# A change to a kernel

A Trainium2 kernel in Tile. Each change is traced through the code before it is run; then its result is given, and at the end why.

## The inputs

From the reference program:

~~~python
D_MODEL = 1024
BATCH = 1
SEQ = 512
DEPTH = 2
S5_WIDTH = D_MODEL // 2
S5_GROUP = 16
S5_GROUPS = S5_WIDTH // S5_GROUP
S5_STATE = 64
FOX_HEAD_DIM = 64
FOX_HEADS = (D_MODEL - S5_WIDTH) // FOX_HEAD_DIM
FOX_WIDTH = FOX_HEADS * FOX_HEAD_DIM
Q_BLOCK = 128
EVEN_IN = S5_WIDTH + 3 * FOX_WIDTH + FOX_HEADS
EVEN_MIX = S5_WIDTH + FOX_WIDTH
POOL_WIDTH = D_MODEL // 2
POOL_WINDOWS = (2, 4, 8, 16)
POOL_GROUPS = len(POOL_WINDOWS)
POOL_GROUP_DIM = POOL_WIDTH // POOL_GROUPS
SGU_WIDTH = D_MODEL // 2
SGU_GROUPS = 4
SGU_GROUP_DIM = SGU_WIDTH // SGU_GROUPS
CHUNK = 128
ODD_IN = POOL_WIDTH + 2 * SGU_WIDTH
ODD_MIX = POOL_WIDTH + SGU_WIDTH
D_FF = 4 * D_MODEL
N_EVEN = (DEPTH + 1) // 2
N_ODD = DEPTH // 2
EPS = 1e-6
kernel_name = 'hybrid_s5_fox_pool_sgu'
_first_inputs = setup_inputs
_narrow_inputs = setup_inputs
~~~

The reference program's inputs, by name, type and shape:

~~~text
x: float32 [1, 512, 1024]
mix_pre_g: float32 [2, 1024]
mix_post_g: float32 [2, 1024]
mlp_pre_g: float32 [2, 1024]
mlp_post_g: float32 [2, 1024]
w_in_even: float32 [1, 1024, 2056]
s5_lam_re: float32 [1, 32, 64]
s5_lam_im: float32 [1, 32, 64]
s5_log_dt: float32 [1, 32]
s5_b_re: float32 [1, 32, 64, 16]
s5_b_im: float32 [1, 32, 64, 16]
s5_c_re: float32 [1, 32, 16, 64]
s5_c_im: float32 [1, 32, 16, 64]
s5_d: float32 [1, 512]
s5_w_glu: float32 [1, 512, 512]
fox_b_f: float32 [1, 8]
w_out_even: float32 [1, 1024, 1024]
w_in_odd: float32 [1, 1024, 1536]
pool_w: float32 [1, 4, 128, 128]
pool_scale: float32 [1, 512]
sgu_ln_g: float32 [1, 512]
sgu_ln_b: float32 [1, 512]
sgu_w_s: float32 [1, 4, 128, 128]
sgu_b_s: float32 [1, 4, 128]
w_out_odd: float32 [1, 1024, 1024]
mlp_w1: float32 [2, 1024, 4096]
mlp_w2: float32 [2, 4096, 1024]
~~~

## The kernel

This version passes the check below. Parts that the changes do not touch are left out, as marked.

~~~python
import math
from contextlib import ExitStack
import concourse.bass as bass
import concourse.tile as tile
from concourse import mybir
from concourse._compat import with_exitstack
F32 = mybir.dt.float32
F32R = mybir.dt.float32r
BF16 = mybir.dt.bfloat16
I32 = mybir.dt.int32
AF = mybir.ActivationFunctionType
ALU = mybir.AluOpType
AX = mybir.AxisListType
PSUM = bass.MemoryType.PSUM
# ... lines 15 to 23 left out
LEAD_O = (1, 0)
LEAD_M = (4, 0)
FIRST = (4, 3)
RESERVE = 2
RES_G = 5
# ... lines 29 to 55 stand in the diff
def constants(np):
    c = np.zeros((128, C_END), np.float32)
    p = np.arange(128)
    eye = np.eye(128, dtype=np.float32)
    c[:, C_ID:C_ID + 128] = eye
# ... lines 61 to 78 left out
    for g, w in enumerate(WINDOWS):
        c[:, C_INV + 16 * g:C_INV + 16 * g + 16] = 1.0 / np.minimum(np.arange(16) + 1.0, w)
    return c
class View:
# ... lines 83 to 88 left out
    def rearrange(self, *a, **k):
        return self._next("rearrange", *a, **k)
    def unsqueeze(self, axis):
        return self._next("unsqueeze", axis)
    def to_broadcast(self, shape):
        return self._next("to_broadcast", shape)
# ... lines 95 to 102 left out
    def shape(self):
# ... lines 104 to 107 left out
    def region(self):
        dims = self.sh.ap
        p0, c0 = divmod(self.sh.offset, self.t.cols)
# ... lines 111 to 120 left out
class Lazy:
    def __init__(self, make, cols, dt, handle, room=None, bank=False):
        self.make, self.cols, self.dt, self.room, self.bank = make, cols, dt, room, bank
# ... lines 124 to 127 left out
        self.last, self.early = None, False
# ... lines 129 to 135 left out
class Program:
    LAT = {
        "PE": {"PE": 0, "ACT": 197, "DVE": 197, "POOL": 224, "SP": 197},
        "ACT": {"PE": 240, "ACT": 153, "DVE": 142, "POOL": 61, "SP": 142},
        "DVE": {"PE": 230, "ACT": 128, "DVE": 127, "POOL": 155, "SP": 128},
        "POOL": {"PE": 224, "ACT": 75, "DVE": 60, "POOL": 97, "SP": 100},
        "SP": {"PE": 0, "ACT": 0, "DVE": 0, "POOL": 0, "SP": 0},
    }
    def __init__(self, engines):
# ... lines 145 to 147 left out
        self.phase = 0
        self.first = 0
        self.hold = None
    def record(self, eng, name, args, kw):
        op = Op()
        op.eng, op.fn, op.args, op.kw, op.name = eng, getattr(self.engines[eng], name), args, kw, name
        op.prio = len(self.ops) + self.shift
        op.boost = self.boost
        op.phase = self.phase
        op.preds, op.succs, op.tiles, op.banks = {}, [], [], []
        outs, ins = [], []
        for k, v in list(enumerate(args)) + list(kw.items()):
# ... lines 160 to 166 stand in the diff
                cols *= x
            passes = 2 if name == "transpose" else 4 if ins[0].dtype == F32 and ins[0].t.dt != BF16 else 1
            op.work = cols * passes * ins[0].shape[0] / 128
            p0 = outs[0].region()[0]
            op.half = (p0, p0 + outs[0].shape[0]) if ins[0].shape[0] == 128 else (0, 128)
            op.narrow = name == "matmul" and ins[0].dtype == F32 and outs[0].shape[0] <= 64
            op.turn = name == "transpose"
        for v in ins:
            self.touch(op, v, False)
        for v in outs:
            self.touch(op, v, True)
        op.preds.pop(id(op), None)
        if self.hold is not None and self.hold.eng == eng:
            op.preds[id(self.hold)] = self.hold
        self.ops.append(op)
    def touch(self, op, v, write):
        t = v.t
        p0, p1, bits = v.region()
        def clash(e):
            return e[1] < p1 and p0 < e[2] and e[3] & bits
# ... lines 187 to 189 left out
        if write:
            if t.bank and op.eng == "PE":
                if t.last is not None:
                    op.preds[id(t.last)] = t.last
                t.last = op
# ... lines 195 to 197 left out
            for lst in (t.writes, t.reads):
                lst[:] = [e for e in lst if not (p0 <= e[1] and e[2] <= p1 and e[3] & ~bits == 0)]
            t.writes.append((op, p0, p1, bits))
        else:
            t.reads.append((op, p0, p1, bits))
        if t.room is not None and t not in op.tiles:
            t.ops.append(op)
            op.tiles.append(t)
            if t.bank:
                op.banks.append(t)
    @staticmethod
    def cost(eng, name, outs, ins, args, kw):
        def free(v):
            n = 1
            for x in v.shape[1:]:
                n *= x
            return n
        n = max([free(v) for v in outs[:1] + ins if v.shape[0] > 1 or len(ins) < 2] or [1])
        psum = any(v.t.bank for v in ins)
        if eng == "PE":
            out = outs[0]
# ... lines 219 to 221 left out
            if ins[0].dtype == F32 and ins[0].t.dt != BF16:
                half = out.shape[0] <= 64 and ins[0].shape[0] <= 64
                return max(80, cols * 1.08) if half else cols * 1.7
            if ins[0].t.dt == BF16:
                return max(40, cols / 2.4 + 3)
            if out.shape[0] <= 64:
                return max(53, cols / 2.4 + 13)
# ... lines 229 to 235 stand in the diff
            if name == "tensor_tensor_scan":
                return 2.1 * n + 67
            fast = name in ("tensor_copy", "tensor_scalar") and not psum
# ... lines 239 to 252 stand in the diff
            src = ins[0].ap if ins and not isinstance(ins[0], View) else args[1].ap
            row = src[-1][1] * 4 if src[-1][0] == 1 else 4
            return v.shape[0] * free(v) * 4 / min(270.0, 0.36 * row)
        return 1600
    def issue(self):
        import heapq
        ops = self.ops
        for n, o in enumerate(ops):
# ... lines 261 to 264 left out
        for o in reversed(ops):
            o.rank = o.ns + max((s_.rank + self.LAT[o.eng][s_.eng] for s_ in o.succs), default=0.0)
        at = 0.0
        for o in ops:
            o.due = at
            if o.eng == "PE":
                at += o.ns
        for o in reversed(ops):
            own = o.due if o.eng == "PE" or not o.succs else math.inf
            o.due = min([own] + [s_.due - self.LAT[o.eng][s_.eng] - o.ns for s_ in o.succs])
        for o in ops:
            if o.eng != "SP":
                o.prio = (1 - DUE) * (o.prio * (1 - RANK) * UNIT - RANK * o.rank) + DUE * o.due - 1e3 * o.boost
                if o.banks and o.eng != "PE":
                    o.prio -= 1e3 * PBOOST
            for t in o.tiles:
                if t.pos is None:
# ... lines 282 to 285 left out
                    if t.bank:
                        t.needs = set(id(p) for u in t.ops if u.eng == "PE" for p in u.preds.values() if p.num < o.num)
# ... lines 288 to 296 left out
        dma = port = 0.0
        now = 0.0
# ... lines 299 to 304 left out
        def may(o):
            for t in o.tiles:
                if t.state == 0:
# ... lines 308 to 312 left out
                    if wake > now:
# ... lines 314 to 317 left out
        while len(order) < total:
            moved = True
            while moved:
                moved = False
                for e in self.engines:
                    if clock[e] > now:
                        continue
                    pick, best = None, None
                    for o in avail[e]:
                        if o.ready <= now and o.wake <= now and not (e == "SP" and head and o is not head[0]):
                            wake = 0.0
                            for t in o.banks:
                                for e2, end in t.used.items():
                                    if e2 != e:
                                        wake = max(wake, end + self.LAT[e2][e])
                            if wake > now:
# ... lines 334 to 337 left out
                            if e == "PE" and o.banks and o.banks[0].state == 1:
                                key -= STICKY * 1e3
                            if e == "PE" and o.narrow != narrow:
                                key += MODE * 1e3
# ... lines 342 to 346 left out
                    avail[e].remove(o)
                    if o in head:
                        head.remove(o)
                    o.start = now
# ... lines 351 to 357 stand in the diff
                            window += 1
                        ns = o.ns
                        if o.narrow != narrow:
                            ns, narrow = ns + 125, o.narrow
# ... lines 362 to 369 left out
                        clock[e] = o.end = now + ns * slow
                    elif o.port:
                        clock[e] = o.end = port = max(now, port) + o.ns
                    else:
                        clock[e] = o.end = now + o.ns
# ... lines 375 to 380 left out
                    for t in o.banks:
                        t.used[e] = max(t.used.get(e, 0.0), o.end)
                    order.append(o)
                    moved = True
                    heapq.heappush(events, (o.end, len(order), o))
                    heapq.heappush(events, (clock[e], len(order) + 0.5, None))
                    for s_ in o.succs:
                        s_.ready = max(s_.ready, o.end + self.LAT[e][s_.eng])
                        s_.left -= 1
                        if not s_.left:
                            avail[s_.eng].append(s_)
                            heapq.heappush(events, (s_.ready, len(order) + 0.25, None))
# ... lines 393 to 396 left out
            now = max(now, events[0][0])
# ... lines 398 to 407 left out
class Room:
# ... lines 409 to 413 left out
    def start(self):
# ... lines 415 to 418 left out
        for t in self.users:
            t.fin = bisect.bisect_right(firsts, t.ops[-1].num)
            first = t.ops[0].num
# ... lines 422 to 446 left out
        self.prog, self.eng = prog, eng
# ... lines 448 to 463 left out
    def alloc(self, cols, dt=F32):
        b = self.try_alloc(cols, dt)
        if b is None:
            raise MemoryError(f"{cols} columns, free {self.idle}")
        return b
# ... lines 469 to 474 left out
    def r(self, lo=0, n=None, p=slice(None)):
        v = self.t.view[p, lo:self.cols if n is None else lo + n]
        return v if self.dt == F32 else v.bitcast(self.dt)
    def f(self, lo=0, n=None, p=slice(None)):
        v = self.t.view[p, lo:self.cols if n is None else lo + n]
        return v if self.dt == F32 else View(v.t, v.sh, v.chain + (("bitcast", (F32,), {}),))
    def free(self):
        assert self.live
        self.s.idle[self.size] += 1
        self.live = False
@with_exitstack
def tile_trunk(ctx: ExitStack, tc: tile.TileContext, x, mix_pre_g, mix_post_g, mlp_pre_g, mlp_post_g,
# ... lines 487 to 489 left out
    prog = Program({"PE": nc.tensor, "ACT": nc.scalar, "DVE": nc.vector, "POOL": nc.gpsimd, "SP": nc.sync})
    PE, A, V, G, SP = (Engine(prog, e) for e in prog.engines)
    pool = ctx.enter_context(tc.tile_pool(name="sb", bufs=1))
    pp = ctx.enter_context(tc.tile_pool(name="ps", bufs=1, space=PSUM))
# ... lines 494 to 498 left out
    alloc = arena.alloc
# ... lines 500 to 514 left out
    ident = ct[:, C_ID:C_ID + 128]
    HALF = (slice(0, 64), slice(64, 128))
    def bank(early=False):
# ... lines 518 to 521 left out
        V.tensor_tensor(o, a, b, op=op)
    def add(o, a, b):
        tt(o, a, b, ALU.add)
    def sub(o, a, b):
        tt(o, a, b, ALU.subtract)
    def mul(o, a, b):
        tt(o, a, b, ALU.mult)
    def ts(o, a, s1, op0, s2=None, op1=None):
# ... lines 530 to 534 left out
        V.scalar_tensor_tensor(o, a, s, b, op0=op0, op1=op1)
    def act(o, a, f, **k):
        A.activation(o, a, f, **k)
    def transpose(o, a, rows=128):
        PE.transpose(o, a, ident[:rows, :rows])
    def boosted(label):
        kept = prog.boost
        prog.boost = BOOST.get(label, kept)
        return kept
    def split(src, hi, lo, scale=None):
# ... lines 545 to 551 left out
        PE.matmul(ps, L[0], R[0], start=first, stop=False)
        PE.matmul(ps, L[0], R[1], start=False, stop=False)
        PE.matmul(ps, L[1], R[0], start=False, stop=last)
    def gelu2(o, src, tmp):
        k = math.sqrt(2.0 / math.pi)
        act(tmp, src, AF.Square, scale=math.sqrt(0.044715 * k))
# ... lines 558 to 560 left out
    class W:
        def __init__(self, src, shape):
# ... lines 563 to 568 left out
            raw = arena.alloc(n)
            kept = boosted(f"W{prog.phase}")
# ... lines 571 to 574 left out
        def at(self, a, lo=0, n=None):
# ... lines 576 to 578 left out
        def free(self):
            for b in self.b:
                b.free()
    class Raw:
        def __init__(self, src, shape):
# ... lines 584 to 587 left out
            kept = boosted(f"W{prog.phase}")
# ... lines 589 to 603 left out
    def plan_mlp(l):
        p = []
        for q in range(4):
            first = FIRST[l] if q == 0 else 0
# ... lines 608 to 624 left out
    def make(src, shape, kind=W):
# ... lines 626 to 643 left out
    X = []
# ... lines 645 to 652 left out
        def at(self, k, lo=0, n=SEQ, step=1):
# ... lines 654 to 659 left out
        def free(self):
            for p in self.b:
                for b in p:
                    b.free()
# ... lines 664 to 672 left out
    def norm_T(i, gpre, hT):
# ... lines 674 to 680 left out
        else:
            parts = sm(2)
# ... lines 683 to 695 left out
    def boundary(i, ps, yp, gpost, gpre, hT):
# ... lines 697 to 705 left out
        else:
            parts = sm(len(ps))
# ... lines 708 to 727 left out
    def block_T(ws, hT, t0=0, n=SEQ, ps=None):
        ps = bank() if ps is None else ps
# ... lines 730 to 732 left out
    def tail(acc, src, first, last, ws, post, label):
        arena.reserve = RESERVE
        prefetch(4)
        for i in range(NT):
# ... lines 737 to 746 left out
            kept = boosted(f"{label}{prog.phase}{i}")
# ... lines 748 to 758 left out
        for L, part in ((hi, 0), (hi, 1), (lo, 0)):
# ... lines 760 to 779 left out
    def mlp(hT, post, before):
        yp = []
        for q in range(4):
            forms, half = [], []
            def finish(ps):
                kept = boosted(f"F{prog.phase}")
# ... lines 786 to 798 left out
                if not even:
                    b, c = half
                    a11, s1, a12, a21 = (b.f(256 * n, 256) for n in range(4))
                    a22, s2, s3, s4 = (c.f(256 * n, 256) for n in range(4))
# ... lines 803 to 806 left out
                    E, F, M = alloc_r(1024), alloc_r(512), [alloc_r(1024) for _ in range(2)]
# ... lines 808 to 816 left out
            first = FIRST[prog.phase // 2] if q == 0 else 0
# ... lines 818 to 844 left out
    A11, S1, A12, A22, S2, S3, S4 = (0, 0), (0, 1), (1, 0), (2, 0), (2, 1), (2, 2), (2, 3)
    class Seven:
        def __init__(self, forms, yp, fresh):
            self.forms, self.yp, self.fresh = forms, yp, fresh
            self.X, self.Z, self.Y = ([bank(True) for _ in range(2)] for _ in range(3))
            self.raw, self.second = [], []
        def mult(self, bank_, p, which, a, w, first=False):
            k, n = which
# ... lines 853 to 855 left out
            ps = bank_[a]
            PE.matmul(ps, lh, w[0], start=first, stop=False, skip_group_check=True)
            PE.matmul(ps, lh, w[1], start=False, stop=False, skip_group_check=True)
            PE.matmul(ps, ll, w[0], start=False, stop=p == 3, skip_group_check=True)
        def part(self, src):
            hl = alloc_r(1024)
            split(src, hl.r(0, 512), hl.r(512, 512))
            return hl, (hl.r(0, 512), hl.r(512, 512))
        def one(self, src, bank_, p, which):
            hl, w = self.part(src)
            for a in range(2):
                self.mult(bank_, p, which, a, w, p == 0)
# ... lines 868 to 871 left out
        def begin(self, p):
            r0, r1 = take().b, take().b
            self.raw.append((r0, r1))
            t = alloc(512)
            kept = boosted(f"T{prog.phase}")
            sub(t.f(), r0.f(512, 512), r0.f(0, 512))
            sub(r0.f(512, 512), r1.f(512, 512), r0.f(512, 512))
            prog.boost = kept
            self.one(r0.f(0, 512), self.X, p, A11)
            self.one(t.f(), self.Z, p, S1)
            t.free()
            self.drop(p, 0)
            if p == 3:
                if self.fresh:
                    self.yp += [alloc(DM) for _ in range(NT)]
# ... lines 887 to 894 stand in the diff
            else:
                add(y, bank_[a], y)
            prog.boost = kept
        def corner(self, p):
            r0, r1 = self.raw[p]
            self.one(r1.f(0, 512), self.Y, p, A12)
            self.drop(p, 1)
            if p == 3:
                for c in range(2):
                    self.collect(1, 0, self.Y, c)
        def middle(self, p):
            r0, r1 = self.raw[p]
            kept = boosted(f"T{prog.phase}")
            add(r0.f(0, 512), r0.f(0, 512), r0.f(512, 512))
            sub(r1.f(0, 512), r1.f(0, 512), r0.f(0, 512))
            prog.boost = kept
            H, L = alloc_r(1024), alloc_r(1024)
            split(r0.f(), H.r(), L.r())
            r0.free()
            return H, L
        def end(self):
            X, Z = self.X, self.Z
# ... lines 917 to 919 left out
            second, third = [], []
            for p in range(4):
                H, L = self.middle(p)
                second.append((H, L))
                for a in range(2):
                    self.mult(X, p, S2, a, (H.r(0, 512), L.r(0, 512)))
            for a in range(2):
                self.collect(1, 1, X, a, True)
            for p, (H, L) in enumerate(second):
                for a in range(2):
                    self.mult(X, p, S3, a, (H.r(512, 512), L.r(512, 512)))
                H.free()
                L.free()
            for a in range(2):
                self.collect(0, 1, X, a)
            for p in range(4):
                r1 = self.raw[p][1]
                H, L = alloc_r(1024), alloc_r(1024)
                split(r1.f(), H.r(), L.r())
                r1.free()
                third.append((H, L))
                for a in range(2):
                    self.mult(X, p, A22, a, (H.r(0, 512), L.r(0, 512)))
            for a in range(2):
                self.collect(0, 0, X, a, True)
            for p, (H, L) in enumerate(third):
                for a in range(2):
                    self.mult(Z, p, S4, a, (H.r(512, 512), L.r(512, 512)))
                H.free()
                L.free()
                self.drop(p, 2)
            for a in range(2):
                self.collect(1, 1, Z, a)
            arena.reserve = 0
            depth[0] = DEPTH
        def tail(self, post, before):
# ... lines 956 to 981 stand in the diff
                                    b.free()
# ... lines 983 to 995 stand in the diff
            arena.reserve = 0
            depth[0] = DEPTH
    def token_block(ps, i, ws, lhs):
        for k in range(KD):
            mm3(ps, lhs(k, i), ws[k // 2].at(k % 2), k == 0, k == KD - 1)
    def token_major(ws, lhs, finish):
        for i in range(NT):
            ps = bank()
            token_block(ps, i, ws, lhs)
            finish(i, ps)
    def load_x():
        X[:] = [alloc(DM) for _ in range(NT)]
        for i in range(NT):
            SP.dma_start(X[i].f(), x[0, 128 * i:128 * i + 128, :])
# ... lines 1010 to 1012 left out
    X[:] = [alloc(DM) for _ in range(NT)]
    lam = alloc(256)
    ldt2 = alloc(16)
    def load_x0(i):
        SP.dma_start(X[i].f(), x[0, 128 * i:128 * i + 128, :])
    idle = fixed(512, BF16, "idle")
    V.memset(idle, 0.0)
    ps = bank()
    for _ in range(NWARM):
# ... lines 1022 to 1025 left out
    for j in range(2):
        SP.dma_start(X[0].f(512 * j, 512), x[0, 0:128, 512 * j:512 * j + 512])
# ... lines 1028 to 1030 left out
    for _ in range(3):
# ... lines 1032 to 1037 left out
    prog.first = len(prog.ops)
# ... lines 1039 to 1049 left out
    prog.boost = BOOST.get("S5D", 0.0)
    ps = bank()
# ... lines 1052 to 1129 left out
    def square_phase(re, im):
# ... lines 1131 to 1133 left out
        sub(nr_, nr_, u_)
# ... lines 1135 to 1137 left out
    prog.boost = BOOST.get("N", 0.0)
    V.tensor_copy(identb, ident)
    V.tensor_copy(maskb, ct[:, C_MASK:C_MASK + 128])
# ... lines 1141 to 1143 left out
    for o, src in ((0, b_re), (256, b_im)):
# ... lines 1145 to 1147 left out
    for o, src in ((0, c_re), (256, c_im)):
# ... lines 1149 to 1151 left out
    SP.dma_start(dbc.f(0, 512, HALF[0]), s5_d[0].partition_broadcast(64))
    vtok = [alloc(1024) for _ in range(NT // 2)]
    for i in range(NT):
        norm_T(i, g_pre, hT)
        X[i].free()
        ps = bank(True)
        token_block(ps, i, wv, lambda k, i: hT.at(k, 128 * i, 128))
        act(vtok[i // 2].f(512 * (i % 2), 512), ps, AF.Copy)
    for w in wv:
        w.free()
    prog.hold = [o for o in prog.ops if o.eng == "POOL"][-1]
    U, Vst, Tb, O = [], [], [], [[], []]
    def bc16(a):
        return a.unsqueeze(2).to_broadcast([128, 16, 16])
# ... lines 1166 to 1175 stand in the diff
        U.extend(alloc(1024) for _ in range(2))
        for q in range(4):
            ps = bank()
            for k in range(4):
                transpose(ps[:, 128 * k:128 * k + 128], Uc[q // 2].f(512 * (q % 2) + 128 * k, 128))
            act(U[q // 2].f(512 * (q % 2), 512), ps, AF.Copy)
        for b in Uc:
            b.free()
    Z, Cb, Cd = [], [], []
    def step_z():
        Z.extend(alloc(1024) for _ in range(2))
        Zr, Zi = (b.f().rearrange("p (r s h) -> p r s h", r=16, s=4) for b in Z)
        tz = alloc(256)
        tz3 = tz.f().rearrange("p (r h) -> p r h", r=16)
        def cmul(o_r, o_i, a_r, a_i, b_r, b_i):
            mul(o_r, b_r, a_r)
            mul(tz3, b_i, a_i)
            sub(o_r, o_r, tz3)
# ... lines 1194 to 1197 left out
        cmul(Zr[:, :, 3], Zi[:, :, 3], bc16(qr), bc16(qi), b3r, b3i)
        for s in (2, 1, 0):
            cmul(Zr[:, :, s], Zi[:, :, s], bc16(ar), bc16(ai), Zr[:, :, s + 1], Zi[:, :, s + 1])
        bt.free()
        Vst.extend(alloc(1024) for _ in range(2))
# ... lines 1203 to 1212 stand in the diff
        Cb.extend(alloc(256) for _ in range(2))
        Cd.extend(alloc(512) for _ in range(2))
        for n, (cb, cd, o) in enumerate(zip(Cb, Cd, (0, 256))):
            G.memset(cd.f(), 0.0)
            ps = bank()
# ... lines 1218 to 1220 left out
            for g, H in enumerate(HALF):
                act(cb.f(0, 256, H).rearrange("p (r h) -> p r h", r=16), src[:, :, g], AF.Copy, scale=-1.0 if n else 1.0)
                act(cd.f(0, 512, H).rearrange("p (r g h) -> p r g h", g=2, h=16)[:, :, g],
                    cb.f(0, 256, H).rearrange("p (r h) -> p r h", r=16), AF.Copy)
        craw.free()
    def step_t():
        low = HALF[0]
        ps = bank()
        for r in range(16):
            for n in range(2):
                PE.matmul(ps[low, 32 * r:32 * r + 32], Z[n].f(64 * r, 64), Cd[n].f(32 * r, 32), start=n == 0, stop=n == 1)
        d3 = dbc.f(0, 512, low).rearrange("p (r h) -> p r h", h=16)
        mul(d3, d3, ct[low, C_DIAG:C_DIAG + 16].unsqueeze(1).to_broadcast([64, 32, 16]))
        add(dbc.f(0, 512, low), ps[low], dbc.f(0, 512, low))
        for b in Z + Cd:
            b.free()
# ... lines 1237 to 1243 stand in the diff
                o = C_IPAD + 16 * (3 - 2 * q - m_)
# ... lines 1245 to 1253 stand in the diff
        tz3 = tz.f().rearrange("p (r h) -> p r h", r=16)
        for n in range(2):
            O[n].extend(alloc(1024) for _ in range(2))
        for n in range(2):
            for b in O[n]:
                G.memset(b.f(), 0.0)
        prev, last = [b.f().rearrange("p (r h) -> p r h", r=16) for b in Cb], []
        for t in range(4):
# ... lines 1262 to 1268 left out
            sub(o_n, o_n, tz3)
            for n, o in enumerate((o_r, o_n)):
                for k in range(2):
                    v = O[n][k].f().rearrange("p (r g t h) -> p r g t h", r=8, g=2, t=4)
                    for g, H in enumerate(HALF):
                        act(v[H, :, g, t], o[H, 8 * k:8 * k + 8], AF.Copy)
            for b in last:
                b.free()
            last, prev = new, [o_r, o_n]
        for b in last + [tz]:
            b.free()
    Ebuf = []
    def step_e():
        for n in range(2):
            Ebuf.append([alloc(1024) for _ in range(2)])
        first = alloc(1024)
        tab = [first.f(272 * m, 272).rearrange("p (r c) -> p r c", r=16) for m in range(2)]
        et = alloc(512)
        def powers(re, im, rows_, n, m):
            t = et.f(0, rows_ * m).rearrange("p (r c) -> p r c", r=rows_)
            b_r, b_i = (v[:, :, n:n + 1].to_broadcast([128, rows_, m]) for v in (re, im))
# ... lines 1290 to 1303 left out
        for q in range(2):
            E = [Ebuf[n][q].f().rearrange("p (r c) -> p r c", r=8) for n in range(2)]
# ... lines 1306 to 1313 left out
    def step_f():
# ... lines 1315 to 1332 left out
        ps = bank()
# ... lines 1334 to 1344 left out
        add(f3(z), f3(z), bfb.f().unsqueeze(1).to_broadcast([128, 4, 8]))
# ... lines 1346 to 1348 left out
        V.reciprocal(p, p)
# ... lines 1350 to 1357 left out
        V.tensor_copy(rep4.rearrange("p (i j) -> p i j", j=4), z.unsqueeze(2).to_broadcast([128, 32, 4]))
        V.tensor_copy(rep16.rearrange("p (i c r) -> p i c r", i=4, c=4),
                      rep4.rearrange("p (i r) -> p i r", i=4).unsqueeze(2).to_broadcast([128, 4, 4, 32]))
        bfb.free()
        tri = alloc(512)
        act(tri.f(0, 128), ct[:, C_TRIL:C_TRIL + 128], AF.Copy)
        G.memset(tri.f(128, 384), 1.0)
        fps = bank()
# ... lines 1366 to 1375 left out
        ts(ft.f(), F_hi.bitcast(F32), mc(3), ALU.mult, mc(2), ALU.add)
        stt(fmov.r(), F_lo.bitcast(F32), mc(4), ft.f(), ALU.mult, ALU.add)
        ft.free()
        Fs.free()
    prog.boost = BOOST.get("R", 0.0)
# ... lines 1381 to 1429 stand in the diff
            b.free()
        tps = bank()
        for t in range(4):
            transpose(tps[:, 128 * t:128 * t + 128], yc.f(128 * t, 128))
        yt, tmp, g2 = (alloc(512) for _ in range(3))
        act(yt.f().rearrange("p (c t) -> p t c", t=4), tps.rearrange("p (t c) -> p t c", t=4), AF.Copy)
# ... lines 1436 to 1450 left out
    def attention(hp, Q1, K1, Q2, K2):
        av = bank()
# ... lines 1453 to 1456 left out
        for blocks, where, groups, (q0, q1) in PHASES:
            prs = [{}, {}]
            sbanks = [[bank() for _ in range(1 + max(w[0] for w in where.values()))] for _ in range(2)]
            for i in blocks:
# ... lines 1461 to 1468 left out
                for hb in range(2):
                    nm, ssum, rs = sm(1), sm(1), sm(1)
                    V.tensor_reduce(nm, pss[hb], axis=AX.X, op=ALU.max, negate=True)
                    pr = alloc(nk)
# ... lines 1473 to 1538 left out
        prog.boost = BOOST.get(step, BOOST.get(kind, 0.0))
# ... lines 1540 to 1568 left out
    prog.boost = 0.0
# ... lines 1570 to 1573 left out
    for m_ in range(4):
        ps = bank()
        for k in range(4):
            hl = y1[k][1]
            L = wg[k // 2].at(k % 2, 128 * m_, 128)
            mm3(ps, L, (hl.r(0, 512), hl.r(512, 512)), k == 0, k == 3)
        t = alloc(512)
        act(t.f(), ps, AF.Tanh, scale=0.5)
# ... lines 1582 to 1599 left out
    prog.phase = 1
# ... lines 1601 to 1613 left out
    prog.phase = 2
# ... lines 1615 to 1622 left out
    ps = bank()
# ... lines 1624 to 1627 left out
    ps = bank()
# ... lines 1629 to 1661 left out
    for g, win in enumerate(WINDOWS):
        w = getw()
        ps = block_T(w.at, hT)
        w.free()
        xc, s0, s1 = bufs
        act(xc.f(PAD, 512), ps, AF.Copy)
        src, k = xc, 1
# ... lines 1669 to 1684 left out
        ps = bank()
# ... lines 1686 to 1688 left out
        split(ps, o.r(0, 512), o.r(512, 512), scale=pscale[:, g:g + 1])
# ... lines 1690 to 1693 left out
    for g in range(4):
# ... lines 1695 to 1700 left out
        for i in range(NT):
            L = tuple(vln[i].r(o + 128 * g, 128) for o in (0, 512))
# ... lines 1703 to 1714 left out
    prog.phase = 3
# ... lines 1716 to 1742 left out
~~~

## The check

Each version is built for the chip and then run in the instruction-level simulator with its race detector on. The run must end, and the outputs must be finite and agree with the reference within bounds. A version can fail by a data race, a semaphore race, a deadlock, NaN or inf, wrong values, a read of memory that it has not written, or a refusal by the build. The simulator fills memory that was never written with NaN and refuses most reads of bytes that still belong to an earlier tile. Tile gives a tile its slot at its first write; tiles of one tag take their slots in the order in which the code first writes them, while other ready work may be reordered; a deadlock over slots is found when the kernel is built.

## Change 1, to the kernel above

~~~diff
--- before.py
+++ after.py
@@ -29,27 +29,27 @@
 DEPTH_B = 4
 AFTER = ("", "", "b0", "", "b1", "", "b2", "c0 c1 c2 b3 c3")
 DEPTH = 5
-LOOKS = {0: (202, 21, 10), 1: (186, 29, 7), 2: (48, 11, 15), 3: (36, 8, 6)}
+LOOKS = {0: (68, 26, 16), 1: (225, 71, 15), 2: (16, 24, 6), 3: (33, 19, 7)}
 HAMT = 3060
 POOLF = 1
 NWARM = 16
-RANK = 0.55
+RANK = 0.5000000000000001
 DUE = 0.0
 ORDER = "f z c q0 a0 u e o q1 t s0 a1 s1 q2 a2 s2 q3 a3 s3".split()
 ACTI = [3]
-PBOOST = 3
-STICKY = 7
-MODE = 10
+PBOOST = 0
+STICKY = 2
+MODE = 9
 STRICT = 1
 LOOK = 200
 LOOKB = 25
 LOOKSP = 10
 BOOST = {
-    "q1": -20, "q3": -5, "q0": 120, "u": -5, "S5D": -20, "s0": 40, "t": 5, "z": -25, "q2": -25, "a0": 85, "a1": 10,
-    "o": -15, "s1": 0, "c": 0, "f": 35, "M10": 70, "M11": 70, "M12": 55, "M13": 20, "O30": 50, "O11": 55, "W2": -45,
-    "M30": 5, "M31": 15, "M32": 65, "M33": 80, "O10": 30, "O32": 0, "O33": 60, "O31": 60, "W1": 10, "O12": 35,
-    "O13": 25, "a3": 15, "s3": -5, "F3": 30, "F1": 70, "e": 0, "s2": 5, "W3": -10, "T1": -15, "Y3": -5, "T3": -5,
-    "R": -5, "Y1": -15, "N": 5,
+    "q1": -75, "q3": -15, "q0": 110, "u": -5, "S5D": 5, "s0": 15, "t": 15, "z": -10, "q2": -60, "a0": 15, "a1": 5,
+    "o": -125, "s1": 20, "c": -20, "f": 0, "M10": 5, "M11": 95, "M12": 90, "M13": 40, "O30": 5, "O11": 65, "W2": 0,
+    "M30": 50, "M31": 20, "M32": 70, "M33": 40, "O10": 10, "O32": 50, "O33": 55, "O31": 80, "W1": 5, "O12": 40,
+    "O13": 5, "a3": 5, "s3": 0, "F3": 45, "F1": 90, "e": 15, "s2": -10, "W3": -30, "T1": 15, "Y3": 25, "T3": 0,
+    "R": 90, "Y1": -60, "N": 15,
 }
 C_ID, C_SEL, C_MASK, C_TRIL, C_IPAD, C_DIAG, C_MISC, C_INV = 0, 128, 256, 384, 512, 736, 752, 768
 C_END = 832
@@ -160,7 +160,7 @@
             if isinstance(v, View):
                 (outs if k in (0, "out", "accum_out") else ins).append(v)
         op.ns = self.cost(eng, name, outs, ins, args, kw)
-        op.port = eng in ("DVE", "POOL") and name == "tensor_tensor" and not any(v.t.bank for v in ins)
+        op.port = (eng == "DVE" and name == "tensor_tensor" and not any(v.t.bank for v in ins)) or (eng == "POOL" and ins != [])
         if eng == "PE":
             cols = 1
             for x in outs[0].shape[1:]:
@@ -229,7 +229,7 @@
             return max(107, cols / 2.4 + 15)
         if eng == "ACT":
             ptr = sum(isinstance(kw.get(k), View) for k in ("bias", "scale", "accum_out"))
-            return 0.833 * n + (67 if psum else 93) + 90 * ptr
+            return 0.833 * n + (83 if psum else 93) + 90 * ptr + 105 * (outs[0].shape[0] < 128)
         if eng == "DVE":
             if name == "reciprocal":
                 return 6.3 * n + 60
@@ -239,14 +239,14 @@
             ptr = 0
             if name in ("tensor_scalar", "scalar_tensor_tensor"):
                 ptr = sum(isinstance(a, View) for a in args[2:4]) - (name == "scalar_tensor_tensor")
-            return (0.52 if fast else 1.04) * n + 67 + 64 * ptr
+            return (0.52 if fast else 1.04) * n + 67 + 64 * ptr + 95 * (n >= 256 and outs[0].shape[0] < 128)
         if eng == "POOL":
             if kw.get("op") == ALU.pow:
                 return 500
             if name == "memset":
                 return 0.83 * n + 36
             if name == "tensor_copy":
-                return 0.83 * n + 180
+                return 0.83 * n + 240
             return 1.7 * n + 165 + 130 * (name == "tensor_scalar")
         if outs:
             v = outs[0]
@@ -351,7 +351,7 @@
                     if e == "SP":
                         clock[e] = now + 440
                         dma = max(dma, now) + o.ns
-                        o.end = dma + 2000
+                        o.end = dma + (4500 if now < 12e3 else 2000)
                     elif e == "PE":
                         while window < int(now / WINDOW):
                             slow, work = (2.0 if work < HAMT else 1.0), 0.0
@@ -887,8 +887,8 @@
                 for c in range(2):
                     self.collect(1, 0, self.X, c, True)
                     self.collect(0, 1, self.Z, c, True)
-        def collect(self, row1, c, bank_, a, first=False):
-            kept = boosted(f"Y{prog.phase}")
+        def collect(self, row1, c, bank_, a, first=False, label="Y"):
+            kept = boosted(f"{label}{prog.phase}")
             y = self.yp[2 * a + row1].f(512 * c, 512)
             if first and self.fresh:
                 act(y, bank_[a], AF.Copy)
@@ -956,26 +956,23 @@
             X, Z = self.X, self.Z
             depth[0] = 0
             arena.reserve = RESERVE
-            parts = [[self.part(self.raw[p][1].f(512, 512)) for p in range(4)]]
+            parts = [[], [], [], []]
             for p in range(4):
+                parts[1].append(self.part(self.raw[p][1].f(512, 512)))
                 H, L = self.middle(p)
-                parts.append([((H, L), (H.r(0, 512), L.r(0, 512))), ((H, L), (H.r(512, 512), L.r(512, 512)))])
-            second, parts = parts[1:], parts[:1]
-            parts.append([s_[0] for s_ in second])
-            parts.append([s_[1] for s_ in second])
-            last = []
+                parts[0].append(((H, L), (H.r(0, 512), L.r(0, 512))))
+                parts[2].append(((H, L), (H.r(512, 512), L.r(512, 512))))
             for p in range(4):
                 r1 = self.raw[p][1]
-                last.append(self.part(r1.f(0, 512)))
+                parts[3].append(self.part(r1.f(0, 512)))
                 r1.free()
-            parts.append(last)
             before()
             for a in range(2):
-                for n, (bank_, which) in enumerate(((Z, S4), (X, S2), (X, S3), (X, A22))):
+                for n, (bank_, which) in enumerate(((X, S2), (Z, S4), (X, S3), (X, A22))):
                     for p in range(4):
                         self.mult(bank_, p, which, a, parts[n][p][1])
                         if a:
-                            if n in (0, 3):
+                            if n in (1, 3):
                                 parts[n][p][0].free()
                             elif n == 2:
                                 for b in parts[n][p][0]:
@@ -983,13 +980,14 @@
                             if n == 3:
                                 self.drop(p, 2)
                             prefetch(4)
+                    if n == 0:
+                        self.collect(1, 1, X, a, label="E")
                     if n == 1:
-                        self.collect(1, 1, X, a)
                         kept = boosted(f"M{prog.phase}{2 * a + 1}")
                         post(2 * a + 1, [(None, 0, 512), (Z[a], 512, 512)], self.yp[2 * a + 1])
                         prog.boost = kept
                     if n == 2:
-                        self.collect(0, 1, X, a)
+                        self.collect(0, 1, X, a, label="E")
                 kept = boosted(f"M{prog.phase}{2 * a}")
                 post(2 * a, [(X[a], 0, 512), (None, 512, 512)], self.yp[2 * a])
                 prog.boost = kept
@@ -1166,10 +1164,12 @@
     def step_u():
         wu = [getw() for _ in range(4)]
         Uc = [alloc(1024) for _ in range(2)]
-        Ucv = [b.f().rearrange("p (g t h) -> p g t h", g=16, t=4) for b in Uc]
+        Ucv = [b.f().rearrange("p (j g e t h) -> p j g e t h", j=4, g=2, e=2, t=4) for b in Uc]
         def put_u(t, ps):
             for q in range(2):
-                act(Ucv[q][:, :, t], ps[:, 256 * q:256 * q + 256].rearrange("p (g h) -> p g h", g=16), AF.Copy)
+                src = ps[:, 256 * q:256 * q + 256].rearrange("p (j e g h) -> p j e g h", j=4, e=2, g=2)
+                for e in range(2):
+                    act(Ucv[q][:, :, :, e, t], src[:, :, e], AF.Copy)
         token_major(wu, lambda k, t: hT.at(k, t, step=4), put_u)
         for w in wu:
             w.free()
@@ -1203,10 +1203,8 @@
         for z, v in zip(Z, Vst):
             for q in range(2):
                 ps = bank()
-                for k in range(8):
-                    for H in HALF:
-                        PE.matmul(ps[H, 64 * k:64 * k + 64], z.f(512 * q + 64 * k, 64, H), ident[H, H],
-                                  start=True, stop=True)
+                for k in range(4):
+                    transpose(ps[:, 128 * k:128 * k + 128], z.f(512 * q + 128 * k, 128))
                 act(v.f(512 * q, 512), ps, AF.Copy)
         tz.free()
     def step_c():
@@ -1237,7 +1235,7 @@
         Tb.extend(alloc(1024) for _ in range(2))
         for b in Tb:
             G.memset(b.f(), 0.0)
-        Tv = [b.f().rearrange("p (r g t h) -> p r g t h", r=8, g=2, t=4) for b in Tb]
+        Tv = [b.f().rearrange("p (j g e t h) -> p j g e t h", j=4, g=2, e=2, t=4) for b in Tb]
         for q in range(2):
             ps = bank()
             for m_, H in enumerate(HALF):
@@ -1245,9 +1243,9 @@
                 PE.matmul(ps[H], ct[low, o:o + 64], dbc.f(0, 512, low), start=True, stop=True)
             for m_, S in enumerate(HALF):
                 for k in range(2):
-                    src = ps[S, 256 * k:256 * k + 256].rearrange("p (r g h) -> p r g h", g=2, h=16)
-                    for g, H in enumerate(HALF):
-                        act(Tv[k][H, :, g, 2 * q + m_], src[:, :, g], AF.Copy)
+                    src = ps[S, 256 * k:256 * k + 256].rearrange("p (j e g h) -> p j e g h", j=4, e=2, g=2)
+                    for e, H in enumerate(HALF):
+                        act(Tv[k][H, :, :, e, 2 * q + m_], src[:, :, e], AF.Copy)
         dbc.free()
     def step_o():
         tz = alloc(256)
@@ -1381,49 +1379,56 @@
     y1 = []
     def s5_run(cb):
         W_ = [bank(), bank()]
-        for r in range(4):
-            pr = 4 * cb + r
-            for H in HALF:
+        for j in range(2):
+            for g, H in enumerate(HALF):
                 for n in range(2):
-                    PE.matmul(W_[n][H, 128 * r:128 * r + 128], Vst[n].f(64 * pr, 64, H),
-                              U[cb // 2].f(128 * (pr % 8), 128, H), start=True, stop=True)
+                    for e_, E_ in enumerate(HALF):
+                        PE.matmul(W_[e_][H, 256 * n + 128 * j:256 * n + 128 * j + 128],
+                                  Vst[n].f(128 * (2 * cb + j) + 64 * g, 64, E_),
+                                  U[cb // 2].f(128 * ((4 * cb + 2 * j + g) % 8), 128, E_), start=True, stop=True)
         e = [b[cb // 2].f(512 * (cb % 2), 512) for b in Ebuf]
         d0 = alloc(512)
         act(d0.f().rearrange("p (r c) -> p r c", r=4),
             mag4[:, 4 * cb:4 * cb + 4].unsqueeze(2).to_broadcast([128, 4, 128]), AF.Copy)
         G.memset(d0.f().rearrange("p (r c) -> p r c", r=4)[:, :, 0:1], 0.0)
-        q = [alloc(512) for _ in range(4)]
-        t0, t1_, t2_, t3 = (b.f() for b in q)
-        mul(t0, W_[0], e[0])
-        mul(t1_, W_[1], e[1])
-        add(t0, t0, t1_)
-        mul(t2_, W_[1], e[0])
-        mul(t3, W_[0], e[1])
-        sub(t2_, t2_, t3)
-        V.tensor_tensor_scan(t1_, d0.f(), t0, initial=0.0, op0=ALU.mult, op1=ALU.add)
-        V.tensor_tensor_scan(t3, d0.f(), t2_, initial=0.0, op0=ALU.mult, op1=ALU.add)
+        P_, Q_ = alloc(1024), alloc(1024)
+        p4, q4 = (b.f().rearrange("p (n j e c) -> p e n j c", n=2, j=2, e=2) for b in (P_, Q_))
+        e4 = [v.rearrange("p (j e c) -> p e j c", j=2, e=2) for v in e]
+        for k in range(2):
+            w = W_[k].rearrange("p (n j c) -> p n j c", n=2, j=2)
+            for o, v in ((p4, e4[0]), (q4, e4[1])):
+                mul(o[:, k], w, v[:, k].unsqueeze(1).to_broadcast([128, 2, 2, 128]))
+        p0, p1, q0, q1 = (b.f(o, 512) for b in (P_, Q_) for o in (0, 512))
+        add(p0, p0, q1)
+        sub(p1, p1, q0)
+        V.tensor_tensor_scan(q0, d0.f(), p0, initial=0.0, op0=ALU.mult, op1=ALU.add)
+        V.tensor_tensor_scan(q1, d0.f(), p1, initial=0.0, op0=ALU.mult, op1=ALU.add)
         d0.free()
         S_ = [alloc(512) for _ in range(2)]
         v3 = lambda a: a.rearrange("p (r c) -> p r c", r=4)
         for b in S_:
             G.memset(v3(b.f())[:, :, 0:1], 0.0)
         sr, si = (v3(b.f())[:, :, 1:128] for b in S_)
-        e0, e1, a0, a2 = (v3(a)[:, :, 0:127] for a in (e[0], e[1], t0, t2_))
-        m1, m3 = (v3(a)[:, :, 0:127] for a in (t1_, t3))
-        mul(sr, e0, m1)
-        mul(a0, e1, m3)
-        sub(sr, sr, a0)
-        mul(si, e0, m3)
-        mul(a2, e1, m1)
-        add(si, si, a2)
-        for b in q:
-            b.free()
+        p0, p1, q0, q1 = (v3(a)[:, :, 0:127] for a in (p0, p1, q0, q1))
+        pn, qn = (b.f().rearrange("p (n r c) -> p n r c", n=2, r=4)[:, :, :, 0:127] for b in (P_, Q_))
+        e0, e1 = (v3(a)[:, :, 0:127].unsqueeze(1).to_broadcast([128, 2, 4, 127]) for a in e)
+        mul(pn, qn, e0)
+        mul(qn, qn, e1)
+        sub(sr, p0, q1)
+        add(si, p1, q0)
+        P_.free()
+        Q_.free()
         yps = bank()
         for r in range(4):
+            c = 128 * (4 * (cb % 2) + r)
+            o = yps[:, 256 * (r // 2):256 * (r // 2) + 256].rearrange("p (e g x) -> p g e x", e=2, g=2)[:, r % 2]
+            PE.matmul(o, U[cb // 2].f(c, 128), Tb[cb // 2].f(c, 128).rearrange("p (e x) -> p e x", e=2),
+                      start=r == 0, stop=False, skip_group_check=True)
+        for r in range(4):
             o, c = yps[:, 128 * r:128 * r + 128], 128 * (4 * (cb % 2) + r)
-            PE.matmul(o, U[cb // 2].f(c, 128), Tb[cb // 2].f(c, 128), start=True, stop=False)
             for n in range(2):
-                PE.matmul(o, S_[n].f(128 * r, 128), O[n][cb // 2].f(c, 128), start=False, stop=n == 1)
+                PE.matmul(o, S_[n].f(128 * r, 128), O[n][cb // 2].f(c, 128), start=False, stop=n == 1,
+                          skip_group_check=True)
         yc = alloc(512)
         act(yc.f().rearrange("p (t g h) -> p g t h", t=4, g=8), yps.rearrange("p (g t h) -> p g t h", g=8, t=4), AF.Copy)
         for b in S_:
~~~

### Trace

1. The hunks in order.
 - Constants: `LOOKS`, `RANK`, `PBOOST`, `STICKY`, `MODE`, `BOOST` change. All but `LOOKS` feed op priorities.
 - `record`: `op.port` now also covers any POOL op that has inputs.
 - `cost`: ACT and DVE terms for outputs under 128 partitions, and the POOL copy price.
 - `issue`: an early SP op ends 4500 after its transfer.
 - `collect`: a `label` argument.
 - `tail` of `Seven`: `parts` rebuilt, S2 ahead of S4, banks X and Z.
 - `step_u`: column order of `Uc`.
 - `step_z`: four 128-wide transposes replace sixteen 64-wide matmuls, into `Vst`.
 - `step_t`: column order of `Tb`.
 - `s5_run`: `W_` banks indexed by e, `P_`/`Q_` of 1024 replace four 512 buffers, `yps` written in two passes.

2. Scheduling hunks. Can a changed priority break data order? `touch` puts clashing accesses into `op.preds`, and `issue` makes an op available only after `s_.left` reaches 0. Priorities choose among available ops, so data order stays. `ins != []` compares a list with an empty list, so no element comparison happens. `outs[0]` in the DVE term is reached only when `n >= 256`. In the ACT term it needs an output View; the printed ACT calls pass a View first. The slot test in `may` is left out, so whether a new order could jam over slots cannot be settled from these lines.

3. `collect(..., label="E")`. The phases that use it give names such as "E1" or "E3", absent from `BOOST`. `prog.boost = BOOST.get(label, kept)` returns the present boost, so there is no KeyError.

4. `tail`. Does interleaving `part` with `middle` read altered data? `part(r1.f(512, 512))` reads columns 512 to 1023; `middle` writes `r0.f(0, 512)` and `r1.f(0, 512)`. These are disjoint. The later `part(r1.f(0, 512))` runs after all the middles, as before.
 Indexing: n=0 pairs (X, S2) with `parts[0]`, the first halves of H and L. n=1 pairs (Z, S4) with `parts[1]`, from r1's second half. n=2 is S3 with the second halves, and n=3 is A22. `end` uses the same sources: S2 with `H.r(0, 512)`, S3 with `H.r(512, 512)`, A22 and S4 with the two halves of r1.
 Frees happen only when a=1: n=1 and n=3 free the single `hl`, and n=2 frees the pair (H, L) after both S2 and S3. n=0 frees nothing. All closed.

5. `tail`, accumulation. X runs S2, `collect(1, 1, X, a)`, then S3, `collect(0, 1, X, a)`, then A22, `post(2 * a)`. Only Z's S4 has moved, behind the first collect. `post(2 * a + 1)` needs Z after S4 and `yp` after collect(1, 1): both precede it. The `first=False` multiplies add to A11 in X and S1 in Z, begun with `p == 0`. Bank order is held by `op.preds[id(t.last)] = t.last`. `drop(p, 2)` at n=3, a=1 still follows every use of that form.

6. `step_u`. Source "p (j e g h)" makes the group 4j+2e+g within half q. The destination column is 256j+128g+64e+16t+h. The four transposes per 512 columns put e into the partition half. So U block 2j+g holds, on half e, group 4j+2e+g. At j=0, g=0, e=1 that is group 2 at block 0, partitions 64 to 127. `[:, :, :, e, t]` and `src[:, :, e]` both have shape p, j, g, h: 128, 4, 2, 16. All 1024 columns are covered by two e and four t.

7. `step_z`. Z column is 64r+16s+h, with partition half g, group 2r+g. Transposing columns 128J..128J+127 gives partition half e=r%2 and output column 64g+state. So `Vst` column 128J+64g, half e, is group 2(2J+e)+g = 4J+2e+g: the same placing as U. Fp32 input against `ident` into an fp32 bank is the form `step_u` uses. Four transposes of 128 fill the 512 fp32 columns of one bank. The removed matmuls had no waits of their own in the code.

8. `step_t`. `Tv[k][H, :, :, e, 2 * q + m_]` has shape 64, 4, 2, 16, as has `src[:, :, e]`. Rows half e, column block 2j+g, sub-block e: block diagonal for group 4j+2e+g, agreeing with step 6. Off-diagonal parts keep the memset zeros.

9. `s5_run`, first matmuls. cb=0, j=0, g=1, n=0: `Vst` column 64, `U` column 128, output `W_[e][64:128, 0:128]`. cb=1, j=1, g=0: `Vst` column 128*3 = 384; U block (4+2)%8 = 6, tile 0. cb=3, j=1, g=1: `Vst` column 128*7+64 = 960, the last 64; U block 15%8 = 7 of tile 1. All in bounds.
 Could two row tiles collide in one bank? The row tile is `E_` and the bank is `W_[e_]`, so each bank is written from one row half only. The Trainium skill, page on PSUM, says different row tiles must not access one bank at the same time, while different column tiles may. The code satisfies that. Row 64 with column 0 is a legal tile position by the TensorE page. Each matmul has start and stop, so cleared bits harm no partial sum.

10. The rotation. `W_[k]` column is 256n+128j+c, pair 2j+k. `p4[:, k]` has shape 128, 2, 2, 128, and `e4` selects pair 2j+k with n broadcast. P holds W·e0 and Q holds W·e1, n major. `add(p0, p0, q1)` is Wr·e0+Wi·e1, and `sub(p1, p1, q0)` is Wi·e0−Wr·e1: the old t0 and t2_. Both k write all 1024 columns before these reads.
 One operand only is in PSUM, and it has fp32 reads. The broadcast operand needs three free dims (n step 0, j, c); the skill's layout `s3s3d3_tt` takes three 3-D patterns, with channels counted apart, so it fits.

11. The scans write q0 and q1 after their readers. Then `pn` = scan·e0 and `qn` = scan·e1 in place over identical addresses. `sub(sr, p0, q1)` gives e0·m1−e1·m3, and `add(si, p1, q0)` gives e0·m3+e1·m1, the old formulas. The tuple of old p0..q1 is evaluated before rebinding. Column 127 of each block is never read after this. Space: 2·1024 columns against 4·512, equal bytes; whether the arena's size classes hold two more 1024 buffers here is in left-out lines.

12. `yps`. r=0 writes columns 0–63 and 128–191; r=1 64–127 and 192–255; r=2 and r=3 the same in 256–511. Column 256j+128e+64g is 64·(4j+2e+g), group order. Do r=1..3 overwrite? `start=r == 0` clears the bank on four quadrants, and the later three find clear bits and overwrite, one of the idioms the PSUM page gives. Can r=1 precede r=0? `t.last` chains them, and U's and Tb's writers for the four blocks are the same ops, so readiness is equal. The `S_` matmuls then add to pair r columns 128r+64g, group 2r+g, with `O` unchanged: the same order. Every column has its bit set by then.

13. Weighing. No fault appears in the layouts, flags or buffer lives. The riskiest new access is the single-start accumulation in `yps`; `start=r == 0` with the bank chain `t.last` closes it. What remains is slot order under new priorities and 1024-column room, both in unseen code. The forecast is a pass.

Verdict before the run: it passes the check (chance of passing: 82 in 100).

### Result

The version passed the check. It also gave the right result on a Trainium2 chip.

## Why change 1 passed

A near version failed with a data race:

~~~text
PsumBankConflict: PSUM bank conflict (core 0): PE WRITE(bank0_1148) and the earlier PE WRITE(bank0_1148) both use PSUM bank 0, partitions 0-31, and nothing orders them: the earlier instruction is PE instruction #472 and engine PE is only synchronized with PE instructions through #461. PSUM collision: two Tensor Engine matmuls from different row tiles (stationary operands at SBUF partitions 0 and 64, tiling mode 64x64) write the same PSUM bank quadrant (partitions 0-63 and 0-63) without ordering. The PE array runs different row tiles of one tiling mode concurrently; on trn2 this is NRT error 1004 (PSUM_COLLISION) at 4 or more fp32 columns per matmul and silently wrong sums at 1-2 columns.
[cut]
~~~

From that version to this one (the hunks that bear on the fault; 12 others are left out):

~~~diff
--- before.py
+++ after.py
@@ -1382,10 +1380,11 @@
     def s5_run(cb):
         W_ = [bank(), bank()]
-        for r in range(4):
-            j, E_ = 2 * cb + r // 2, HALF[r % 2]
+        for j in range(2):
             for g, H in enumerate(HALF):
                 for n in range(2):
-                    PE.matmul(W_[n][H, 128 * r:128 * r + 128], Vst[n].f(128 * j + 64 * g, 64, E_),
-                              U[cb // 2].f(128 * ((2 * j + g) % 8), 128, E_), start=True, stop=True)
+                    for e_, E_ in enumerate(HALF):
+                        PE.matmul(W_[e_][H, 256 * n + 128 * j:256 * n + 128 * j + 128],
+                                  Vst[n].f(128 * (2 * cb + j) + 64 * g, 64, E_),
+                                  U[cb // 2].f(128 * ((4 * cb + 2 * j + g) % 8), 128, E_), start=True, stop=True)
         e = [b[cb // 2].f(512 * (cb % 2), 512) for b in Ebuf]
         d0 = alloc(512)
@@ -1393,14 +1392,16 @@
             mag4[:, 4 * cb:4 * cb + 4].unsqueeze(2).to_broadcast([128, 4, 128]), AF.Copy)
         G.memset(d0.f().rearrange("p (r c) -> p r c", r=4)[:, :, 0:1], 0.0)
-        q = [alloc(512) for _ in range(4)]
-        t0, t1_, t2_, t3 = (b.f() for b in q)
-        mul(t0, W_[0], e[0])
-        mul(t1_, W_[1], e[1])
-        add(t0, t0, t1_)
-        mul(t2_, W_[1], e[0])
-        mul(t3, W_[0], e[1])
-        sub(t2_, t2_, t3)
-        V.tensor_tensor_scan(t1_, d0.f(), t0, initial=0.0, op0=ALU.mult, op1=ALU.add)
-        V.tensor_tensor_scan(t3, d0.f(), t2_, initial=0.0, op0=ALU.mult, op1=ALU.add)
+        P_, Q_ = alloc(1024), alloc(1024)
+        p4, q4 = (b.f().rearrange("p (n j e c) -> p e n j c", n=2, j=2, e=2) for b in (P_, Q_))
+        e4 = [v.rearrange("p (j e c) -> p e j c", j=2, e=2) for v in e]
+        for k in range(2):
+            w = W_[k].rearrange("p (n j c) -> p n j c", n=2, j=2)
+            for o, v in ((p4, e4[0]), (q4, e4[1])):
+                mul(o[:, k], w, v[:, k].unsqueeze(1).to_broadcast([128, 2, 2, 128]))
+        p0, p1, q0, q1 = (b.f(o, 512) for b in (P_, Q_) for o in (0, 512))
+        add(p0, p0, q1)
+        sub(p1, p1, q0)
+        V.tensor_tensor_scan(q0, d0.f(), p0, initial=0.0, op0=ALU.mult, op1=ALU.add)
+        V.tensor_tensor_scan(q1, d0.f(), p1, initial=0.0, op0=ALU.mult, op1=ALU.add)
         d0.free()
         S_ = [alloc(512) for _ in range(2)]
~~~

The risky place is the first matmul group of `s5_run`. The new `Vst` layout puts the groups of even and odd pairs on the two partition halves, while `g` still picks the output half `H`, so the stationary operand now starts at partition 0 or 64 independently of `H`.

The near version wrote `W_[n][H, 128 * r:128 * r + 128]` with `E_ = HALF[r % 2]`. Even r used row tile 0 and odd r row tile 64, both into bank `W_[n]` and, for one `H`, the same quadrants. The message names exactly this shape: two PE writes, "stationary operands at SBUF partitions 0 and 64", both on partitions 0-63, with nothing ordering them. The pair is likely r=0 and r=1 at g=0; the message does not name the lines.

This version writes `W_[e_]` with operands on `E_`, so each of these two banks gets one row tile only. `w = W_[k].rearrange("p (n j c) -> p n j c", n=2, j=2)` reads the new layout back.

The rule stands in the message and in the Trainium skill's PSUM page: different row tiles must not write one bank and quadrant at the same time. In the older passing kernel `Vst` and output shared `H`, so the two row tiles wrote different quadrants. The bank chain `t.last` in `touch` orders the issue and did not make the near version safe.

The trace in hindsight. The forecast was right. Step 9 decided it: it asked whether two row tiles could meet in one bank and closed that with the row tile being `E_` and the bank `W_[e_]`. Step 13 names `yps` as the riskiest access, while the near version's run broke at the kind of write that step 9 closes. Steps 2, 11 and 13 left slot order and arena room to left-out lines; the result settles both for this build, and the chip run gave the right values.

To carry over. When a relayout lets the stationary operand's partition half differ from the output's half, list for each PSUM bank and quadrant which row tiles write it. Give row tiles of one tiling mode different banks or different quadrants, or order their writes, because issue order on PE alone does not separate row tiles of one tiling mode.
